# Relative-bias table expansion: smaller DRAM scratch of row copies, one store, and per-head skewed loads from the Pool queue

A Trainium2 kernel in raw Bass, reviewed for correctness before it was run.

## The reference

~~~python
import math
import jax, jax.numpy as jnp
from jax import lax
import numpy as np
D_MODEL = 1024
BATCH = 1
SEQ = 256
DEPTH = 2
N_HEADS = 16
HEAD_DIM = D_MODEL // N_HEADS
NSA_KV_HEADS = 4
NSA_GROUP = N_HEADS // NSA_KV_HEADS
CMP_BLOCK = 32
CMP_STRIDE = 16
CMP_HIDDEN = 256
SEL_BLOCK = 64
SEL_TOPK = 16
WINDOW = 512
NSA_QBLOCK = 64
FOX_QBLOCK = 128
D_FF = int(round(8 * D_MODEL / 3 / 256)) * 256
N_BUCKETS = 32
MAX_DISTANCE = 128
N_A_LAYERS = DEPTH // 2
N_B_LAYERS = DEPTH - N_A_LAYERS
HD = N_HEADS * HEAD_DIM
KVD = NSA_KV_HEADS * HEAD_DIM
NSA_IN = HD + 6 * KVD + 3 * N_HEADS
EPS = 1e-6
NEG_INF = -1e30
SEL_FORCE = 1e4
kernel_name = 'yoco_nsa_fox_macaron_trunk'
def rms_norm(x, g):
    xf = x.astype(jnp.float32)
    y = xf * lax.rsqrt(jnp.mean(xf * xf, axis=-1, keepdims=True) + EPS)
    return (y * g.astype(jnp.float32)).astype(x.dtype)
def swiglu(h, w_in, w_out):
    a, b = jnp.split(h @ w_in, 2, axis=-1)
    return (jax.nn.silu(a) * b) @ w_out
def t5_bucket(dist):
    dist = jnp.maximum(dist, 0)
    max_exact = N_BUCKETS // 2
    scaled = jnp.log(jnp.maximum(dist, 1).astype(jnp.float32) / max_exact) / math.log(MAX_DISTANCE / max_exact)
    large = jnp.minimum(max_exact + (scaled * (N_BUCKETS - max_exact)).astype(jnp.int32), N_BUCKETS - 1)
    return jnp.where(dist < max_exact, dist, large).astype(jnp.int32)
def masked_softmax(logits, mask):
    p = jax.nn.softmax(jnp.where(mask, logits, NEG_INF), axis=-1)
    return jnp.where(mask, p, 0.0)
def compress_blocks(x_kv, pos, w1, w2):
    B, T, G, dh = x_kv.shape
    n_cmp = (T - CMP_BLOCK) // CMP_STRIDE + 1
    idx = np.arange(n_cmp)[:, None] * CMP_STRIDE + np.arange(CMP_BLOCK)[None, :]
    blocks = x_kv[:, idx] + pos[None, None, :, None, :]
    flat = jnp.moveaxis(blocks, 3, 2).reshape(B, n_cmp, G, CMP_BLOCK * dh)
    return jax.nn.silu(flat @ w1) @ w2
def nsa_mixer(h, w_in, cmp_pos, cmp_w1, cmp_w2, rel_bias, w_out):
    B, T, _ = h.shape
    G, R, dh, QB = NSA_KV_HEADS, NSA_GROUP, HEAD_DIM, NSA_QBLOCK
    scale = dh ** -0.5
    q, kc, vc, ks, vs, kw, vw, gl = jnp.split(h @ w_in, [HD + i * KVD for i in range(7)], axis=-1)
    q = q.reshape(B, T, G, R, dh)
    gl = gl.reshape(B, T, G, R, 3)
    kc, vc, ks, vs, kw, vw = (a.reshape(B, T, G, dh) for a in (kc, vc, ks, vs, kw, vw))
    k_cmp = compress_blocks(kc, cmp_pos[0], cmp_w1[0], cmp_w2[0])
    v_cmp = compress_blocks(vc, cmp_pos[1], cmp_w1[1], cmp_w2[1])
    n_cmp = k_cmp.shape[1]
    cmp_start = np.arange(n_cmp) * CMP_STRIDE
    cmp_end = jnp.asarray(cmp_start + CMP_BLOCK - 1)
    n_sel = T // SEL_BLOCK
    k_sel = min(SEL_TOPK, n_sel)
    sel_start = np.arange(n_sel) * SEL_BLOCK
    overlap = jnp.asarray(((cmp_start[:, None] < sel_start[None, :] + SEL_BLOCK)
                           & (cmp_start[:, None] + CMP_BLOCK > sel_start[None, :])).astype(np.float32))
    ks_blk = ks.reshape(B, n_sel, SEL_BLOCK, G, dh).transpose(0, 3, 1, 2, 4)
    vs_blk = vs.reshape(B, n_sel, SEL_BLOCK, G, dh).transpose(0, 3, 1, 2, 4)
    kw_pad = jnp.pad(kw, ((0, 0), (WINDOW, 0), (0, 0), (0, 0)))
    vw_pad = jnp.pad(vw, ((0, 0), (WINDOW, 0), (0, 0), (0, 0)))
    L_win = WINDOW + QB
    tbl_group = rel_bias.reshape(N_BUCKETS, G, R)
    gather_blocks = jax.vmap(jax.vmap(lambda blk, ix: blk[ix]))
    group_bias = jax.vmap(lambda tb, bk: tb[bk], in_axes=(1, 1), out_axes=1)
    blk_id = jnp.arange(n_sel)
    within = jnp.arange(SEL_BLOCK)
    def head_bias(bucket):
        return jnp.moveaxis(rel_bias[bucket], -1, 0).reshape(G, R, *bucket.shape)
    def chunk(i):
        t0 = i * QB
        tpos = t0 + jnp.arange(QB)
        qc = lax.dynamic_slice_in_dim(q, t0, QB, axis=1)
        gc = jax.nn.sigmoid(lax.dynamic_slice_in_dim(gl, t0, QB, axis=1).astype(jnp.float32))
        dist_c = tpos[:, None] - cmp_end[None, :]
        s_c = jnp.einsum('bqgrd,bngd->bgrqn', qc, k_cmp).astype(jnp.float32) * scale + head_bias(t5_bucket(dist_c))
        p_c = masked_softmax(s_c, dist_c >= 0)
        o_c = jnp.einsum('bgrqn,bngd->bqgrd', p_c.astype(v_cmp.dtype), v_cmp)
        imp = jnp.einsum('bgrqn,ns->bgqs', p_c, overlap)
        cur = (tpos // SEL_BLOCK)[:, None]
        forced = (blk_id == 0) | (blk_id == cur) | (blk_id == cur - 1)
        score = jnp.where(blk_id > cur, -SEL_FORCE, imp + jnp.where(forced, SEL_FORCE, 0.0))
        _, sel = lax.top_k(score, k_sel)
        k_g = gather_blocks(ks_blk, sel).reshape(B, G, QB, k_sel * SEL_BLOCK, dh)
        v_g = gather_blocks(vs_blk, sel).reshape(B, G, QB, k_sel * SEL_BLOCK, dh)
        spos = (sel[..., None] * SEL_BLOCK + within).reshape(B, G, QB, k_sel * SEL_BLOCK)
        dist_s = tpos[:, None] - spos
        bias_s = jnp.moveaxis(group_bias(tbl_group, t5_bucket(dist_s)), -1, 2)
        s_s = jnp.einsum('bqgrd,bgqld->bgrql', qc, k_g).astype(jnp.float32) * scale + bias_s
        p_s = masked_softmax(s_s, (dist_s >= 0)[:, :, None])
        o_s = jnp.einsum('bgrql,bgqld->bqgrd', p_s.astype(v_g.dtype), v_g)
        k_w = lax.dynamic_slice_in_dim(kw_pad, t0, L_win, axis=1)
        v_w = lax.dynamic_slice_in_dim(vw_pad, t0, L_win, axis=1)
        kpos = t0 - WINDOW + jnp.arange(L_win)
        dist_w = tpos[:, None] - kpos[None, :]
        mask_w = (dist_w >= 0) & (dist_w < WINDOW) & (kpos >= 0)[None, :]
        s_w = jnp.einsum('bqgrd,blgd->bgrql', qc, k_w).astype(jnp.float32) * scale + head_bias(t5_bucket(dist_w))
        p_w = masked_softmax(s_w, mask_w)
        o_w = jnp.einsum('bgrql,blgd->bqgrd', p_w.astype(v_w.dtype), v_w)
        gc = gc.astype(o_c.dtype)
        o = gc[..., 0:1] * o_c + gc[..., 1:2] * o_s + gc[..., 2:3] * o_w
        return o.reshape(B, QB, HD)
    out = lax.map(chunk, jnp.arange(T // QB))
    return jnp.moveaxis(out, 0, 1).reshape(B, T, HD) @ w_out
def shared_kv(x, g, w_kvf, b_f):
    B, T, _ = x.shape
    k, v, fl = jnp.split(rms_norm(x, g) @ w_kvf, [HD, 2 * HD], axis=-1)
    log_f = jax.nn.log_sigmoid(fl.astype(jnp.float32) + b_f.astype(jnp.float32))
    c = jnp.cumsum(log_f, axis=1)
    return (k.reshape(B, T, N_HEADS, HEAD_DIM), v.reshape(B, T, N_HEADS, HEAD_DIM), c)
def fox_mixer(h, w_q, k, v, c_cum, w_out):
    B, T, _ = h.shape
    QB = FOX_QBLOCK
    scale = HEAD_DIM ** -0.5
    q = (h @ w_q).reshape(B, T, N_HEADS, HEAD_DIM)
    cT = jnp.transpose(c_cum, (0, 2, 1))
    kpos = jnp.arange(T)
    def chunk(i):
        t0 = i * QB
        tpos = t0 + jnp.arange(QB)
        qc = lax.dynamic_slice_in_dim(q, t0, QB, axis=1)
        cq = lax.dynamic_slice_in_dim(cT, t0, QB, axis=2)
        s = jnp.einsum('bqhd,bkhd->bhqk', qc, k).astype(jnp.float32) * scale + cq[..., None] - cT[:, :, None, :]
        p = masked_softmax(s, kpos[None, :] <= tpos[:, None])
        o = jnp.einsum('bhqk,bkhd->bqhd', p.astype(v.dtype), v)
        return o.reshape(B, QB, HD)
    out = lax.map(chunk, jnp.arange(T // QB))
    return jnp.moveaxis(out, 0, 1).reshape(B, T, HD) @ w_out
def setup_inputs(seed: int = 0) -> dict:
    key = jax.random.key(seed)
    ks = jax.random.split(key, 17)
    nrm = jax.random.normal
    f32 = jnp.float32
    x = nrm(ks[0], (BATCH, SEQ, D_MODEL), f32)
    norm_g = 1.0 + 0.05 * nrm(ks[1], (DEPTH, 3, D_MODEL), f32)
    ffn_w_in = nrm(ks[2], (DEPTH, 2, D_MODEL, 2 * D_FF), f32) * D_MODEL ** -0.5
    ffn_w_out = nrm(ks[3], (DEPTH, 2, D_FF, D_MODEL), f32) * D_FF ** -0.5
    nsa_w_in = nrm(ks[4], (N_A_LAYERS, D_MODEL, NSA_IN), f32) * D_MODEL ** -0.5
    nsa_cmp_pos = 0.5 * nrm(ks[5], (N_A_LAYERS, 2, CMP_BLOCK, HEAD_DIM), f32)
    nsa_cmp_w1 = nrm(ks[6], (N_A_LAYERS, 2, CMP_BLOCK * HEAD_DIM, CMP_HIDDEN), f32) * (CMP_BLOCK * HEAD_DIM) ** -0.5
    nsa_cmp_w2 = nrm(ks[7], (N_A_LAYERS, 2, CMP_HIDDEN, HEAD_DIM), f32) * CMP_HIDDEN ** -0.5
    nsa_w_out = nrm(ks[8], (N_A_LAYERS, HD, D_MODEL), f32) * HD ** -0.5
    rel_bias = 0.5 * nrm(ks[9], (N_BUCKETS, N_HEADS), f32)
    kv_norm_g = 1.0 + 0.05 * nrm(ks[10], (D_MODEL,), f32)
    fox_w_kvf = jnp.concatenate([nrm(ks[11], (D_MODEL, 2 * HD), f32) * D_MODEL ** -0.5,
                                 0.1 * nrm(ks[12], (D_MODEL, N_HEADS), f32) * D_MODEL ** -0.5], axis=1)
    fox_b_f = 4.0 + 0.5 * nrm(ks[13], (N_HEADS,), f32)
    fox_w_q = nrm(ks[14], (N_B_LAYERS, D_MODEL, HD), f32) * D_MODEL ** -0.5
    fox_w_out = nrm(ks[15], (N_B_LAYERS, HD, D_MODEL), f32) * HD ** -0.5
    final_g = 1.0 + 0.05 * nrm(ks[16], (D_MODEL,), f32)
    return {'x': x, 'norm_g': norm_g, 'ffn_w_in': ffn_w_in, 'ffn_w_out': ffn_w_out,
            'nsa_w_in': nsa_w_in, 'nsa_cmp_pos': nsa_cmp_pos, 'nsa_cmp_w1': nsa_cmp_w1,
            'nsa_cmp_w2': nsa_cmp_w2, 'nsa_w_out': nsa_w_out, 'rel_bias': rel_bias,
            'kv_norm_g': kv_norm_g, 'fox_w_kvf': fox_w_kvf, 'fox_b_f': fox_b_f,
            'fox_w_q': fox_w_q, 'fox_w_out': fox_w_out, 'final_g': final_g}
def reference(x, norm_g, ffn_w_in, ffn_w_out, nsa_w_in, nsa_cmp_pos, nsa_cmp_w1, nsa_cmp_w2,
              nsa_w_out, rel_bias, kv_norm_g, fox_w_kvf, fox_b_f, fox_w_q, fox_w_out, final_g):
    k_sh = v_sh = c_sh = None
    for l in range(DEPTH):
        if l == N_A_LAYERS:
            k_sh, v_sh, c_sh = shared_kv(x, kv_norm_g, fox_w_kvf, fox_b_f)
        x = x + 0.5 * swiglu(rms_norm(x, norm_g[l, 0]), ffn_w_in[l, 0], ffn_w_out[l, 0])
        h = rms_norm(x, norm_g[l, 1])
        if l < N_A_LAYERS:
            x = x + nsa_mixer(h, nsa_w_in[l], nsa_cmp_pos[l], nsa_cmp_w1[l], nsa_cmp_w2[l], rel_bias, nsa_w_out[l])
        else:
            j = l - N_A_LAYERS
            x = x + fox_mixer(h, fox_w_q[j], k_sh, v_sh, c_sh, fox_w_out[j])
        x = x + 0.5 * swiglu(rms_norm(x, norm_g[l, 2]), ffn_w_in[l, 1], ffn_w_out[l, 1])
    return rms_norm(x, final_g)
_drawn_inputs = setup_inputs
def setup_inputs(seed=0):
    import zlib
    import numpy as np
    out = dict(_drawn_inputs(seed))
    spreads = {}
    factors = {'kv_norm_g': 4.158}
    for name, (base, spread) in spreads.items():
        noise = np.random.default_rng([zlib.crc32(name.encode()), seed]).standard_normal(out[name].shape)
        drawn = base * np.exp(spread * noise) if base else spread * noise
        out[name] = __import__('jax').numpy.asarray(drawn.astype(out[name].dtype))
    for name, factor in factors.items():
        out[name] = (out[name] * factor).astype(out[name].dtype)
    return out
~~~

## The kernel before

This version passed the check below.

Parts that the change does not touch are left out, as marked.

~~~python
import math
from contextlib import ExitStack
import numpy as np
import concourse.bass as bass
from concourse import mybir
F32 = mybir.dt.float32
F32R = mybir.dt.float32r
BF16 = mybir.dt.bfloat16
ALU = mybir.AluOpType
ACT = mybir.ActivationFunctionType
AX = mybir.AxisListType
P = 128
SEQ, D = 256, 1024
NT = SEQ // P
KT = D // P
H, DH = 16, 64
G = 4
KVD = G * DH
DFF = 2816
FC = 256
NJ = DFF // FC
CMP_BLOCK, CMP_STRIDE, CMP_HIDDEN = 32, 16, 256
NCMP = (SEQ - CMP_BLOCK) // CMP_STRIDE + 1
GN = G * NCMP
HN = 8 * NCMP
NB, MAXD = 32, 128
NG = 3 * H
EPS = 1e-6
NEG = -1e30
SCALE = DH ** -0.5
CW = 512
UNIT = 4 * CW
RING = 3
FFN_UNITS = 3 * NJ
U_FFN0 = 0
U_NSA = U_FFN0 + FFN_UNITS
U_CMP = [U_NSA + 6, U_NSA + 10]
U_NSAQ = [U_NSA + 8, U_NSA + 12]
U_NSA_OUT = U_NSA + 14
U_FFN1 = U_NSA_OUT + 4
U_KV = U_FFN1 + FFN_UNITS
U_FFN2 = U_KV + 8
U_FOXQ = U_FFN2 + FFN_UNITS
U_FOX_OUT = U_FOXQ + 4
U_FFN3 = U_FOX_OUT + 4
U_END = U_FFN3 + FFN_UNITS
U_FFN = [U_FFN0, U_FFN1, U_FFN2, U_FFN3]
TURNS = ["ffn0", "nsa", "ffn1", "kv", "ffn2", "fox", "ffn3"]
GAIN = {"ffn0": 0, "nsa": 1, "ffn1": 2, "ffn2": 3, "fox": 4, "ffn3": 5, "kv": 6}
NORMS = ["ffn0", "nsa", "ffn1", "kv", "fox", "ffn3", "final"]
ADDS = ["ffn0", "nsa", "ffn1", "ffn2", "fox", "ffn3"]
TILE0 = ["nsa", "kv", "fox"]
ADD_BEFORE = {"nsa": "ffn0", "ffn1": "nsa", "kv": "ffn1", "fox": "ffn2", "ffn3": "fox", "final": "ffn3"}
# ... lines 54 to 56 left out
CMP_PIECES = [(0, 0), (1, 0), (0, 1), (1, 1)]
# ... lines 58 to 65 left out
def yoco_trunk(nc, x, norm_g, ffn_w_in, ffn_w_out, nsa_w_in, nsa_cmp_pos, nsa_cmp_w1, nsa_cmp_w2,
               nsa_w_out, rel_bias, kv_norm_g, fox_w_kvf, fox_b_f, fox_w_q, fox_w_out, final_g, out):
    ctx = ExitStack()
    with ctx:
        def sb(name, shape, dt=F32):
            return ctx.enter_context(nc.sbuf_tensor(name, shape, dt))
        def ps(name):
            return ctx.enter_context(nc.psum_tensor(name, [P, 512], F32))
        def sem(name):
            return ctx.enter_context(nc.semaphore(name))
# ... lines 76 to 88 left out
        kblk = sb("kblk", [P, 2, 8, SEQ])
        bias = sb("bias", [P, H, SEQ])
        work = sb("work", [P, 3072])
        fhi = sb("fhi", [P, 16, GN], F32R)
# ... lines 93 to 153 left out
        onat = xn[:, :, :].rearrange("p t (h d) -> p t h d", h=H)
        rows = low[0:H, 0:512]
        rfl = rows[:, 0:SEQ]
        raux = rows[:, SEQ:2 * SEQ]
        finalb = work[:, 0:D]
        squares_out = work[:, D:2 * D]
        fexp = work[0:H, 0:SEQ]
        flog = work[0:H, SEQ:2 * SEQ]
        fcor = work[0:H, 2 * SEQ:3 * SEQ]
        frec = work[0:H, 3 * SEQ:4 * SEQ]
        acc = [ps(f"acc{i}") for i in range(4)]
        inb = [ps(f"inb{i}") for i in range(2)]
        tb = [ps(f"tb{i}") for i in range(2)]
        tbanks = [tb[0], tb[1], acc[2], acc[3]]
        s_raw = [sem(f"raw_loaded{s}") for s in range(RING)]
        s_hi = sem("unit_hi")
        s_lo = sem("unit_lo")
        s_used = sem("unit_used")
        s_x = [sem(f"x_loaded{t}") for t in range(NT)]
        s_small = [sem(f"small_loaded{i}") for i in range(4)]
        s_small2 = sem("small_loaded_later")
        s_const = sem("consts")
        s_setup_t = sem("setup_turned")
        s_setup = sem("setup_copied")
        s_rows = sem("bias_rows")
        s_rows_out = sem("bias_rows_stored")
        s_bias = sem("bias_loaded")
        s_biasc = sem("biasc_ready")
        s_sumsq = sem("sumsq")
        s_rms = sem("rms")
        s_rstd = sem("rstd_ready")
        s_rstd_h = sem("rstd_by_head")
        s_tt = sem("turned")
        s_thi = sem("turned_hi")
        s_tlo = sem("turned_lo")
        s_silu = sem("silu_done")
        s_g = sem("hidden_ready")
        s_gt = sem("hidden_turned")
        s_ghi = sem("hidden_hi")
        s_glo = sem("hidden_lo")
        s_in0 = sem("hidden_cols_tile0")
        s_out_bank = sem("ffn_out_bank")
        s_tile0 = sem("tile0_done")
        s_ot = sem("o_turned")
        s_ohi = sem("o_hi")
        s_olo = sem("o_lo")
        s_xadd = sem("x_added")
        s_nat_a = sem("chunk_copied_act")
        s_nat_d = sem("chunk_copied_dve")
        s_rt = sem("round_turned")
        s_ra = sem("round_copied_act")
        s_rd = sem("round_copied_dve")
        s_tailw = sem("small_split")
        s_tail = sem("tail_done")
        s_tailc = sem("gates_copied")
        s_tailt = sem("gates_turned")
        s_half0 = sem("first_half_hi")
        s_half1 = sem("first_half_lo")
        s_gate = sem("gate_ready")
        s_fsum = sem("windows_summed")
        s_fhi = sem("windows_hi")
        s_flo = sem("windows_lo")
        s_hid = sem("cmp_hidden")
        s_hidt = sem("cmp_hidden_turned")
        s_hidc = sem("cmp_hidden_copied")
        s_cmp2 = sem("cmp_out")
        s_kcb = sem("cmp_kv_ready")
        s_sc = sem("cmp_scores")
        s_csh = sem("cmp_shifted")
        s_cexp = sem("cmp_exp")
        s_cp = sem("cmp_probs")
        s_cpt = sem("cmp_probs_turned")
        s_cpc = sem("cmp_probs_copied")
        s_co = sem("cmp_values")
        s_cog = sem("cmp_gated")
        s_qk = sem("scores")
        s_max = sem("max_done")
        s_nmax = sem("negmax_ready")
        s_exp = sem("probs_ready")
        s_pt = sem("probs_turned")
        s_pta = sem("pT_act")
        s_ptd = sem("pT_dve")
        s_pv = sem("values_done")
        s_on = sem("o_gated")
        s_cadd = sem("cmp_added")
        s_oadd = sem("o_added")
        s_fa = sem("fl_abs_ready")
        s_fexp = sem("fl_exp_act")
        s_flog = sem("fl_log")
        s_neg = sem("neg_c_ready")
        s_cst = sem("neg_c_stored")
        s_cb = sem("neg_c_loaded")
        s_ct = sem("c_turned")
        s_cq = sem("c_by_query")
        s_decay = sem("decay_ready")
        s_fg = sem("final_gain")
        s_fin = sem("final_squares")
        s_rfin = sem("final_rstd")
        s_y = sem("y_ready")
        s_ya = sem("y_ready_act")
        s_out = sem("out_stored")
        s_step = sem("dve_step")
        s_pstep = sem("pool_step")
        scratch_b = nc.dram_tensor("bias_rows_dram", [P, H, 512], F32).ap()
        scratch_c = nc.dram_tensor("neg_c_dram", [H, SEQ], F32).ap()
        block = ctx.enter_context(nc.Block())
        @block.sync
        def _(sp):
            def load(u, halves, number=None):
                if number is not None or u >= RING:
                    sp.wait_ge(s_lo, (u if number is None else number) - RING + 1)
                for dst, src in halves:
                    sp.dma_start(dst, src).then_inc(s_raw[u % RING], 16)
            def ffn_in(f, j, half, u):
                w = ffn_w_in[f // 2, f % 2][half * 512:(half + 1) * 512, :]
                w = w.rearrange("(k p) n -> p k n", p=P)
                r = raw[u % RING][:, :].rearrange("p (k n) -> p k n", k=4)
                return [(r[:, :, 0:FC], w[:, :, bass.ds(j * FC, FC)]),
                        (r[:, :, FC:2 * FC], w[:, :, bass.ds(j * FC + DFF, FC)])]
            def ffn_out(f, j, u):
                w = ffn_w_out[f // 2, f % 2]
                r = raw[u % RING][:, :].rearrange("p (k n) -> p k n", k=2)
                return [(r[:, k, :], w[bass.ds(j * FC + k * P, P), :]) for k in range(2)]
            def ffn(f):
                b = U_FFN[f]
                for i in range(2):
                    load(b + i, ffn_in(f, 0, i, b + i))
                    if b + i == 0:
                        sp.dma_start(xs[:, 1, :], x[0, P:2 * P, :]).then_inc(s_x[1], 16)
                with sp.Fori(1, NJ) as j:
                    for i in range(3):
                        u = b + 2 + i
                        halves = ffn_in(f, j, i, u) if i < 2 else ffn_out(f, j - 1, u)
                        load(u, halves, 3 * (j - 1) + max(u, RING))
                u = b + FFN_UNITS - 1
                load(u, ffn_out(f, NJ - 1, u))
            def matrix(w, b, chunks):
                for c, col in enumerate(chunks):
                    for i in range(2):
                        u = b + 2 * c + i
                        wr = w[i * 512:(i + 1) * 512, col:col + CW].rearrange("(k p) n -> p k n", p=P)
                        r = raw[u % RING][:, :].rearrange("p (k n) -> p k n", k=4)
                        load(u, [(r[:, 0:2], wr[:, 0:2]), (r[:, 2:4], wr[:, 2:4])])
            sp.dma_start(xs[:, 0, :], x[0, 0:P, :]).then_inc(s_x[0], 16)
            ffn(0)
            matrix(nsa_w_in[0], U_NSA, [D, D + 2 * KVD, D + 4 * KVD])
            for xk in range(2):
                for i in range(2):
                    u = U_CMP[xk] + i
                    wr = nsa_cmp_w1[0, xk, i * 1024:(i + 1) * 1024, :].rearrange("(k p) n -> p k n", p=P)
                    r = raw[u % RING][:, :].rearrange("p (k n) -> p k n", k=8)
                    load(u, [(r[:, 0:4], wr[:, 0:4]), (r[:, 4:8], wr[:, 4:8])])
                matrix(nsa_w_in[0], U_NSAQ[xk], [xk * CW])
            matrix(nsa_w_out[0], U_NSA_OUT, [0, CW])
            ffn(1)
            matrix(fox_w_kvf, U_KV, [0, CW, 2 * CW, 3 * CW])
            ffn(2)
            matrix(fox_w_q[0], U_FOXQ, [0, CW])
            matrix(fox_w_out[0], U_FOX_OUT, [0, CW])
            ffn(3)
            for t in range(NT):
                for n, done in enumerate([s_y, s_ya]):
                    cols = slice(n * CW, (n + 1) * CW)
                    sp.wait_ge(done, t + 1)
                    sp.dma_start(out[0, t * P:(t + 1) * P, cols], xn[:, t, cols]).then_inc(s_out, 16)
            sp.wait_ge(s_out, 16 * 2 * NT)
        @block.tensor
        def _(pe):
            def turn(name, t):
                for e in range(2):
                    if name == "ffn0":
                        pe.wait_ge(s_x[t], 16)
                    elif name != "ffn2":
                        pe.wait_ge(s_xadd, added(name, t, e))
                    for k in range(4):
                        mm = pe.transpose(tbanks[2 * t + e][:, k * P:(k + 1) * P],
                                          xs[:, t, (4 * e + k) * P:(4 * e + k + 1) * P], ident[:, :])
                    mm.then_inc(s_tt, 1)
            def three(o, lh, ll, rh, rl, start, stop):
                pe.matmul(o, lh, rh, start=start, stop=False, skip_group_check=True)
                pe.matmul(o, lh, rl, start=False, stop=False, skip_group_check=True)
                return pe.matmul(o, ll, rh, start=False, stop=stop, skip_group_check=True)
            def rows4(slot, half, t, o, wait_third=None):
                tok = slice(t * P, (t + 1) * P)
                for k in range(4):
                    if k == 2 and wait_third:
                        pe.wait_ge(*wait_third)
                    kk = 4 * half + k
                    mm = three(o, thi[:, kk, tok], tlo[:, kk, tok], whi[slot][:, k * CW:(k + 1) * CW],
                               wlo[slot][:, k * CW:(k + 1) * CW], kk == 0, kk == KT - 1)
                return mm
            def unit_in(slot, half, banks, need):
                pe.wait_ge(s_lo, need)
                for t in range(NT):
                    mm = rows4(slot, half, t, banks[t][:, :])
                mm.then_inc(s_used, 1)
            def unit(b, c, half, banks):
                u = b + 2 * c + half
                unit_in(u % RING, half, banks, u + 1)
# ... lines 353 to 387 left out
            def out_columns(slot, t, k, n, last=False):
                h_hi, h_lo = (ghi_last, glo_last) if last else (ghi, glo)
                tok = slice(t * P, (t + 1) * P)
                col = slice(k * D + n * CW, k * D + (n + 1) * CW)
                return three(acc[2 * t + n][:, :], h_hi[:, k, tok], h_lo[:, k, tok],
                             whi[slot][:, col], wlo[slot][:, col], False, last and k == 1)
# ... lines 394 to 408 left out
            def ffn(f, following=None):
# ... lines 410 to 416 left out
                for a in acc:
                    pe.matmul(a[:, :], zeros[:, :], zeros[:, :].unsqueeze(1).broadcast_to([32, 4, P]),
                              start=True, stop=False, skip_group_check=True)
                hidden_turn(2 * (n0 + 1))
# ... lines 421 to 457 left out
            def tail(cols):
                for k in range(KT):
                    col = slice(k * cols, (k + 1) * cols)
                    mm = three(acc[2][0:cols, 0:SEQ], gwhi[:, col], gwlo[:, col], thi[:, k, :], tlo[:, k, :],
                               k == 0, k == KT - 1)
# ... lines 463 to 580 left out
            def compress(xk, i):
                u = U_CMP[xk] + i
                pe.wait_ge(s_lo, u + 1)
                for k in range(8):
                    c = 8 * i + k
                    col = slice(k * CMP_HIDDEN, (k + 1) * CMP_HIDDEN)
                    win = slice(c * GN, (c + 1) * GN)
                    mm = three(acc[xk][0:GN, 0:CMP_HIDDEN], win_hi[:, win], win_lo[:, win],
                               whi[u % RING][:, col], wlo[u % RING][:, col], c == 0, c == 15)
# ... lines 590 to 714 left out
        def _(act):
# ... lines 716 to 733 left out
            def rms(name):
                act.wait_ge(s_sumsq, NT * NORMS.index(name) + NT)
                act.activation(ss[:, NT:2 * NT], ss[:, 0:NT], ACT.Sqrt, bias=epst[:, :],
                               scale=1.0 / D).then_inc(s_rms, 1)
            def normed(name):
                act.wait_ge(s_rstd, NORMS.index(name) + 1)
            def turned_half(name, t, e):
                tok = slice(t * P, (t + 1) * P)
                bank = tbanks[2 * t + e]
                act.wait_ge(s_tt, 4 * TURNS.index(name) + 2 * t + e + 1)
# ... lines 744 to 772 left out
            def hidden_last_hi(n, t):
                act.wait_ge(s_gt, n)
                tok = slice(t * P, (t + 1) * P)
                act.copy(ghi_last[:, :, tok],
                         tb[0][:, :].rearrange("p (k n) -> p k n", k=2)[:, :, tok]).then_inc(s_ghi, 1)
# ... lines 778 to 811 left out
            def exps(n):
                act.wait_ge(s_nmax, n + 1)
                for i in range(4):
                    t, h = divmod(i, 2)
                    c0, w = (h * P, P) if t == 0 else (2 * P + h * SEQ, SEQ)
                    act.activation(probs[:, n % 2, c0:c0 + w], probs[:, n % 2, c0:c0 + w], ACT.Exp,
                                   bias=nmx[:, n % 4, i:i + 1],
                                   accum_out=lsum[:, n % 4, i:i + 1]).then_inc(s_exp, 1)
            def pt_copy(n):
# ... lines 821 to 857 left out
            act.mul(kd[:, 0, 0:2].rearrange("p k g u d -> p (k g) u d"),
                    inb[0][:, :].rearrange("p (g d) -> p g d", d=DH).unsqueeze(2)
                    .broadcast_to([P, 8, 2, DH]), rstd[:, 0:1]).then_inc(s_nat_a, 1)
            hi(U_NSA + 4)
            def kv_copy(bank, kind, a, used):
                act.wait_ge(s_used, used)
                act.mul(kd[:, 0, kind], bank[:, 0:KVD].rearrange("p (g d) -> p g d", d=DH).unsqueeze(2)
                        .broadcast_to([P, G, 2, DH]), rstd[:, 0:1])
                act.mul(vd[:, 0, a, :], bank[:, KVD:2 * KVD], rstd[:, 0:1]).then_inc(s_nat_a, 1)
            def even_tokens(r):
# ... lines 868 to 881 left out
            def cmp_hidden_copy(xk):
# ... lines 883 to 888 left out
                for c in range(2):
                    ins = act.copy(hidv[:, c], src[:, c * GN:(c + 1) * GN].rearrange("p (g n) -> p g n", g=G)
                                   .unsqueeze(2).broadcast_to([P, G, 4, NCMP]))
                ins.then_inc(s_hidc, 1)
            even_tokens(0)
# ... lines 894 to 955 left out
            act.wait_ge(s_fexp, 1)
            act.activation(flog, fexp, ACT.Ln, bias=1.0).then_inc(s_flog, 1)
            hi(U_KV + 5)
            act.wait_ge(s_used, U_KV + 4)
# ... lines 960 to 995 left out
            for t in range(NT):
# ... lines 997 to 1000 left out
                act.activation(half_sq[:, NT + t:NT + t + 1], half_sq[:, t:t + 1], ACT.Identity,
                               bias=epst[:, :], scale=1.0 / D).then_inc(s_fin, 1)
                act.wait_ge(s_xadd, added("final", t, 1))
                act.activation(squares_out[:, CW:2 * CW], xs[:, t, CW:2 * CW], ACT.Square,
                               accum_out=ss[:, t:t + 1]).then_inc(s_fin, 1)
                act.wait_ge(s_fin, 3 * t + 3)
                act.activation(ss[:, NT + t:NT + t + 1], ss[:, t:t + 1], ACT.Sqrt,
                               bias=half_sq[:, NT + t:NT + t + 1], scale=1.0 / D).then_inc(s_rms, 1)
                act.wait_ge(s_rfin, t + 1)
                act.mul(xn[:, t, CW:2 * CW], xn[:, t, CW:2 * CW], rstd[:, t:t + 1]).then_inc(s_ya, 1)
        @block.vector
        def _(dve):
# ... lines 1013 to 1031 left out
            def turned_half(name, t, e):
                tok = slice(t * P, (t + 1) * P)
                bank = tbanks[2 * t + e]
                dve.wait_ge(s_thi, 4 * TURNS.index(name) + 2 * t + e + 1)
# ... lines 1036 to 1044 left out
            def o_lo(g, first):
                dve.wait_ge(s_ohi, first + g + 1)
                ks = slice(2 * g, 2 * g + 2)
                dve.tensor_tensor(tlo[:, ks, :].rearrange("p k n -> p (k n)"), inb[1][:, :],
                                  thi[:, ks, :].rearrange("p k n -> p (k n)").bitcast(F32),
# ... lines 1050 to 1069 left out
            def hidden_last_lo(n, t):
                dve.wait_ge(s_ghi, n)
                tok = slice(t * P, (t + 1) * P)
                dve.tensor_tensor(glo_last[:, :, tok], tb[0][:, :].rearrange("p (k n) -> p k n", k=2)[:, :, tok],
                                  ghi_last[:, :, tok].bitcast(F32), ALU.subtract).then_inc(s_glo, 1)
# ... lines 1075 to 1121 left out
            def add_max(n, p, table0):
                for i in (2, 3, 0, 1):
# ... lines 1124 to 1126 left out
                    if t:
                        dst = probs[:, n % 2, 2 * P + h * SEQ:2 * P + (h + 1) * SEQ]
                        src = acc[2 * (n % 2)][:, h * SEQ:(h + 1) * SEQ]
                        tab = bias[:, 2 * p + h, :]
                    else:
                        dst = probs[:, n % 2, h * P:(h + 1) * P]
# ... lines 1133 to 1141 left out
            def output(n, p, branch, direct):
# ... lines 1143 to 1149 left out
                else:
# ... lines 1151 to 1154 left out
                    if n >= 10:
                        dve.wait_ge(s_oadd, n - 9)
                dve.tensor_tensor(dst, o, w[:, :].rearrange("p (t h) -> p t h", t=2).unsqueeze(3)
                                  .broadcast_to([P, 2, 2, DH]), ALU.mult).then_inc(s_on, 1)
            def items(n0, count, pair, table0, branch, between):
                for i in range(count + 1):
# ... lines 1161 to 1193 left out
            dve.tensor_scalar(kd[:, 1, 0:2].rearrange("p k g u d -> p (k g) u d"),
                              inb[1][:, :].rearrange("p (g d) -> p g d", d=DH).unsqueeze(2)
                              .broadcast_to([P, 8, 2, DH]), rstd[:, 1:2], None, ALU.mult).then_inc(s_nat_d, 1)
            lo(U_NSA + 4)
            def kv_copy(bank, kind, a, used):
                dve.wait_ge(s_used, used)
                dve.tensor_scalar(kd[:, 1, kind], bank[:, 0:KVD].rearrange("p (g d) -> p g d", d=DH)
                                  .unsqueeze(2).broadcast_to([P, G, 2, DH]), rstd[:, 1:2], None, ALU.mult)
                dve.tensor_scalar(vd[:, 1, a, :], bank[:, KVD:2 * KVD], rstd[:, 1:2], None, ALU.mult).then_inc(s_nat_d, 1)
            def odd_tokens(r):
# ... lines 1204 to 1207 left out
            def windows(xk):
                dve.wait_ge(s_ra, 2 * xk + 2)
                dve.wait_ge(s_rd, 2 * xk + 2)
                for th in range(2):
                    tok = k2[:, xk].rearrange("p g (n t) -> p t g n", t=8)[:, :, :, th:th + NCMP]
                    pos = posT[:, 16 * xk + 8 * th:16 * xk + 8 * th + 8].unsqueeze(2).unsqueeze(3)
                    ins = dve.tensor_tensor(
                        fsum[:, xk, th * 8 * GN:(th + 1) * 8 * GN].rearrange("p (t g n) -> p t g n", t=8, g=G),
                        tok, pos.broadcast_to([P, 8, G, NCMP]), ALU.add)
                ins.then_inc(s_fsum, 1)
            def window_lo(xk):
# ... lines 1219 to 1251 left out
            def cmp_keys_values():
# ... lines 1253 to 1257 left out
                for e in range(2):
                    v = inb[1][0:HN, 64 + e * DH:64 + (e + 1) * DH].unsqueeze(1).broadcast_to([HN, 8, DH])
                    ins = dve.tensor_tensor(vblk[:, e], v,
                                            blkmask[:, :].unsqueeze(2).broadcast_to([HN, 8, DH]), ALU.mult)
                ins.then_inc(s_kcb, 1)
            pcr = pc.rearrange("p (r n) -> p r n", n=NCMP)
            def cmp_shift():
# ... lines 1265 to 1267 left out
                step(dve.tensor_reduce(cmx[:, :], pcr, AX.X, ALU.max))
                dve.tensor_tensor(pcr, pcr, cmx[:, :].unsqueeze(2).broadcast_to([P, NT * H, NCMP]),
                                  ALU.subtract).then_inc(s_csh, 1)
            def cmp_probs():
                dve.wait_ge(s_cexp, 1)
                step(dve.tensor_reduce(csum[:, :], pcr, AX.X, ALU.add))
                for t in range(NT):
                    ins = dve.tensor_tensor(pc4[:, t], pc4[:, t],
                                            cmask01[:, t, :].unsqueeze(1).broadcast_to([P, H, NCMP]), ALU.mult)
                ins.then_inc(s_cp, 1)
                step(dve.reciprocal(cw[:, :], csum[:, :]))
# ... lines 1279 to 1283 left out
            def cmp_gated(c):
                t, e = CMP_PIECES[c]
                dve.wait_ge(s_co, c + 1)
                if c:
                    dve.wait_ge(s_cadd, c)
                w = cw[:, t * H + 8 * e:t * H + 8 * e + 8].unsqueeze(2).broadcast_to([P, 8, DH])
                dve.tensor_tensor(ctmp, inb[1][:, :].rearrange("p (h d) -> p h d", h=8), w,
                                  ALU.mult).then_inc(s_cog, 1)
            dve.wait_ge(s_bias, 64)
            add_max(0, 0, lambda h: bias[:, h, P:2 * P])
            q_half(10, 2)
            q_half(11, 3)
            cmp_keys_values()
            items(0, 16, lambda i: i % 8, lambda h: bias[:, h, P:2 * P], lambda i: 1 + i // 8,
                  {1: cmp_shift, 3: cmp_probs, 6: lambda: cmp_gated(0), 7: lambda: cmp_gated(1),
                   8: lambda: cmp_gated(2), 9: lambda: cmp_gated(3), 11: lambda: o_lo(0, 0),
# ... lines 1300 to 1311 left out
            dve.tensor_tensor(gwlo[:, 0:KT * H], fl_w[:, :, :].rearrange("p k n -> p (k n)"),
                              gwhi[:, 0:KT * H].bitcast(F32), ALU.subtract).then_inc(s_tailw, 1)
            dve.tensor_copy(rstd_h[:, :, :], rstd[:, :].unsqueeze(2).broadcast_to([P, NT, H])).then_inc(s_rstd_h, 1)
            lo(U_KV + 3)
            dve.wait_ge(s_used, U_KV + 2)
# ... lines 1317 to 1339 left out
            lo(U_KV + 6)
            step(dve.tensor_tensor_scan(rfl, fcor, flog, 0.0, ALU.mult, ALU.add))
            dve.tensor_scalar(raux, rfl, -1.0, None, ALU.mult).then_inc(s_neg, 1)
            for i in range(2, 4):
                upper(12 + i, kblk[DH:P, 1, 2 * i:2 * i + 2, :])
            lo(U_KV + 7)
            dve.wait_ge(s_used, U_KV + 6)
            dve.tensor_scalar(vf[:, 1, 0:CW], inb[1][:, :], rstd[:, 1:2], None, ALU.mult).then_inc(s_nat_d, 1)
            dve.wait_ge(s_ct, 1)
            dve.tensor_copy(cq[:, :, :].rearrange("p t h -> p (t h)"), acc[2][:, 0:NT * H]).then_inc(s_cq, 1)
            lo(U_KV + 8)
            turned("ffn2", 0)
            dve.wait_ge(s_used, U_KV + 8)
            dve.tensor_scalar(vf[:, 1, CW:2 * CW], acc[1][:, :], rstd[:, 1:2], None, ALU.mult).then_inc(s_nat_d, 1)
            lo(U_KV + 9)
            turned("ffn2", 1)
            lo(U_FFN2 + 2)
            ffn(2)
            boundary("fox", U_FOXQ + 1, lambda t: ffn_add(2, t))
            lo(U_FOXQ + 3)
            chunk_q(acc[1], 0, U_FOXQ + 2)
            lo(U_FOXQ + 4)
            q_half(16, 0)
            q_half(17, 1)
            lo(U_FOXQ + 5)
            chunk_q(inb[1], 1, U_FOXQ + 4)
            dve.wait_ge(s_decay, H // 4)
            add_max(16, 0, lambda h: decay0[:, h, :])
            q_half(18, 2)
            q_half(19, 3)
            items(16, 8, lambda i: i, lambda h: decay0[:, h, :], lambda i: None,
                  {3: lambda: o_lo(0, 4), 5: lambda: o_lo(1, 4), 7: lambda: o_lo(2, 4)})
            o_lo(3, 4)
            dve.wait_ge(s_lo, U_FOX_OUT + 3)
            lo(U_FOX_OUT + 3)
            for t in range(NT):
                mixer_add("fox", U_FOX_OUT, 0, t)
            lo(U_FOX_OUT + 4)
            mixer_add("fox", U_FOX_OUT, 1, 0)
            boundary("ffn3", U_FFN3 + 1, lambda t: mixer_add("fox", U_FOX_OUT, 1, t))
            ffn(3)
            dve.wait_ge(s_fg, 16)
            for t in range(NT):
                if t:
                    ffn_add(3, t)
                dve.wait_ge(s_xadd, added("final", t, 1))
                step(dve.tensor_tensor(xn[:, t, :], xs[:, t, :], finalb, ALU.mult))
                dve.wait_ge(s_rms, NORMS.index("final") + t + 1)
                dve.reciprocal(rstd[:, t:t + 1], ss[:, NT + t:NT + t + 1]).then_inc(s_rfin, 1)
                dve.wait_ge(s_rfin, t + 1)
                dve.tensor_scalar(xn[:, t, 0:CW], xn[:, t, 0:CW], rstd[:, t:t + 1], None,
                                  ALU.mult).then_inc(s_y, 1)
        @block.gpsimd
        def _(pool):
            steps = [0]
            def step(ins):
                steps[0] += 1
                ins.then_inc(s_pstep, 1)
                pool.wait_ge(s_pstep, steps[0])
            pool.memset(epst[:, :], EPS)
            step(pool.memset(ident[:, :], 0.0))
            pool.affine_select(out=ident[:, :], in_=ident[:, :], compare_op=ALU.not_equal, fill=1.0, base=0,
                               pattern=[[-1, P]], channel_multiplier=1).then_inc(s_const, 1)
            pool.memset(zeros[:, :], 0.0)
            step(pool.memset(cmask[:, :], 0.0))
            pool.affine_select(out=cmask[:, :], in_=cmask[:, :], compare_op=ALU.is_ge, fill=NEG, base=0,
                               pattern=[[-1, P]], channel_multiplier=1)
            step(pool.memset(cmask01[:, :, :], 1.0))
            for t in range(NT):
                pool.affine_select(out=cmask01[:, t, :], in_=cmask01[:, t, :], compare_op=ALU.is_ge, fill=0.0,
                                   base=t * P - (CMP_BLOCK - 1), pattern=[[-CMP_STRIDE, NCMP]],
                                   channel_multiplier=1)
            step(pool.memset(blkmask[:, :], 1.0))
            step(pool.affine_select(out=blkmask[:, :], in_=blkmask[:, :], compare_op=ALU.is_ge, fill=0.0,
                                    base=0, pattern=[[-NCMP, 8]], channel_multiplier=1))
            pool.affine_select(out=blkmask[:, :], in_=blkmask[:, :], compare_op=ALU.is_ge, fill=0.0,
                               base=NCMP - 1, pattern=[[NCMP, 8]], channel_multiplier=-1)
            pool.memset(kcb[:, :, :, :], 0.0)
            pool.memset(kblk[:, :, :, :], 0.0).then_inc(s_const, 1)
            small = [(gate_w[:, :, :], nsa_w_in[0, :, D + 6 * KVD:].rearrange("(k p) n -> p k n", p=P)),
                     (fl_w[:, :, :], fox_w_kvf[:, 2 * D:].rearrange("(k p) n -> p k n", p=P)),
                     (w2k[:, :, 0, :], nsa_cmp_w2[0, 0].rearrange("(c p) d -> p c d", p=P)),
                     (w2k[:, :, 1, :], nsa_cmp_w2[0, 0].rearrange("(c p) d -> p c d", p=P)),
                     (w2v[:, :, :], nsa_cmp_w2[0, 1].rearrange("(c p) d -> p c d", p=P)),
                     (bf[:, :], fox_b_f.rearrange("(h a) -> h a", a=1))]
            for dst, src in small:
                pool.dma_start(dst, src).then_inc(s_small2, 16)
            pool.wait_ge(s_setup, 2)
            starts = bucket_starts()
            for b in range(NB):
                near, far = starts[b], starts[b + 1] - 1
                pool.tensor_copy(rows[:, SEQ - 1 - far:SEQ - near],
                                 tbT[:, b:b + 1].broadcast_to([H, far - near + 1]))
            pool.memset(rows[:, SEQ:2 * SEQ], NEG).then_inc(s_rows, 1)
            pool.wait_ge(s_rows, 1)
            for i in range(4):
                hs = slice(4 * i, 4 * i + 4)
                pool.dma_start(scratch_b[:, hs, :].rearrange("p h m -> h p m"),
                               rows[hs].unsqueeze(1).broadcast_to([4, P, 512])).then_inc(s_rows_out, 16)
                pool.wait_ge(s_rows_out, 16 * (i + 1))
                pool.dma_start(bias[:, hs, :], bass.AP(tensor=scratch_b.tensor, offset=4 * i * 512 + P - 1,
                                                       ap=[[H * 512 - 1, P], [512, 4], [1, SEQ]])
                               ).then_inc(s_bias, 16)
                pool.wait_ge(s_bias, 16 * (i + 1))
            step(pool.memset(biasc, NEG))
            end = CMP_BLOCK - 1
            pool.tensor_copy(biasc[:, 1], bias[:, :, end:end + (NCMP - 1) * CMP_STRIDE + 1:CMP_STRIDE])
            pool.tensor_copy(biasc[:, 0, :, 0:7],
                             bias[:, :, P + end:P + end + 6 * CMP_STRIDE + 1:CMP_STRIDE]).then_inc(s_biasc, 1)
            def split(u):
                pool.wait_ge(s_raw[u % RING], 32 * (u // RING + 1))
                pool.wait_ge(s_used, u - RING + 1)
                pool.wait_ge(s_hi, u)
                pool.tensor_copy(whi[u % RING][:, :], raw[u % RING][:, :]).then_inc(s_hi, 1)
                pool.wait_ge(s_lo, u)
                pool.wait_ge(s_hi, u + 1)
                pool.tensor_tensor(wlo[u % RING][:, :], raw[u % RING][:, :],
                                   whi[u % RING][:, :].bitcast(F32), ALU.subtract).then_inc(s_lo, 1)
            split(U_NSA_OUT + 2)
            for c, (t, e) in enumerate(CMP_PIECES):
                pool.wait_ge(s_on, 4 * e + 4)
                pool.wait_ge(s_cog, c + 1)
                o = onat[:, t, 8 * e:8 * e + 8, :]
                pool.tensor_tensor(o, o, ctmp, ALU.add).then_inc(s_cadd, 1)
            pool.wait_ge(s_cadd, len(CMP_PIECES))
            for n in range(8, 16):
                pool.wait_ge(s_on, n + 1)
                o = onat[:, :, 2 * (n % 8):2 * (n % 8) + 2, :]
                pool.tensor_tensor(o, o, otmp[:, n % 2], ALU.add).then_inc(s_oadd, 1)
            pool.wait_ge(s_neg, 1)
            pool.dma_start(scratch_c, raux).then_inc(s_cst, 16)
            pool.wait_ge(s_cst, 16)
            pool.dma_start(bias[:, :, :].rearrange("p h n -> p (h n)"),
                           bass.AP(tensor=scratch_c.tensor, offset=0, ap=[[0, P], [1, H * SEQ]])
                           ).then_inc(s_cb, 16)
            pool.wait_ge(s_cb, 16)
            pool.wait_ge(s_cq, 1)
            cmask_h = cmask[:, :].unsqueeze(1).broadcast_to([P, 4, P])
            for h in range(0, H, 4):
                d0, d1 = decay0[:, h:h + 4, :], bias[:, h:h + 4, :]
                step(pool.tensor_tensor(d0, d1[:, :, 0:P], cmask_h, ALU.add))
                pool.tensor_tensor(d0, d0, cq[:, 0, h:h + 4].unsqueeze(2).broadcast_to([P, 4, P]), ALU.add)
                step(pool.tensor_tensor(d1, d1, cq[:, 1, h:h + 4].unsqueeze(2).broadcast_to([P, 4, SEQ]),
                                        ALU.add))
                pool.tensor_tensor(d1[:, :, P:SEQ], d1[:, :, P:SEQ], cmask_h, ALU.add).then_inc(s_decay, 1)
            split(U_FOX_OUT + 2)
            pool.wait_ge(s_on, 24)
            pool.dma_start(finalb, final_g.partition_broadcast(P)).then_inc(s_fg, 16)
_INS = ["x", "norm_g", "ffn_w_in", "ffn_w_out", "nsa_w_in", "nsa_cmp_pos", "nsa_cmp_w1", "nsa_cmp_w2",
        "nsa_w_out", "rel_bias", "kv_norm_g", "fox_w_kvf", "fox_b_f", "fox_w_q", "fox_w_out", "final_g"]
def kernel(**inputs):
    import concourse.bacc as bacc
    from concourse.bass_utils import run_bass_kernel_spmd
    nc = bacc.Bacc("TRN2", target_bir_lowering=False, num_devices=1)
    arrays, args = {}, []
    for name in _INS:
        a = np.ascontiguousarray(inputs[name])
        arrays[f"in_{name}"] = a
        args.append(nc.dram_tensor(f"in_{name}", a.shape, mybir.dt.from_np(a.dtype), kind="ExternalInput").ap())
    out = nc.dram_tensor("out", (1, SEQ, D), F32, kind="ExternalOutput").ap()
    yoco_trunk(nc, *args, out)
    r = run_bass_kernel_spmd(nc, [arrays], core_ids=[0])
    return r.results[0]["out"]
~~~

## The change

The bias table `bias[p, h, s] = row[h, 127 - p + s]` is built by storing the per-head rows to DRAM and reading them back with a skewed access pattern. The new version keeps 16 copies of each row instead of 128, so the store shrinks from 4 MiB to 512 KiB and becomes one DMA. Each load then covers one head: 16 copies, eight partitions per copy with a step of -1. The sixteen loads are issued back to back and Pool waits once for all of them.

~~~diff
--- before.py
+++ after.py
@@ -253,9 +253,9 @@
         s_ya = sem("y_ready_act")
         s_out = sem("out_stored")
         s_step = sem("dve_step")
         s_pstep = sem("pool_step")
-        scratch_b = nc.dram_tensor("bias_rows_dram", [P, H, 512], F32).ap()
+        scratch_b = nc.dram_tensor("bias_rows_dram", [16, H, 512], F32).ap()
         scratch_c = nc.dram_tensor("neg_c_dram", [H, SEQ], F32).ap()
         block = ctx.enter_context(nc.Block())
         @block.sync
         def _(sp):
@@ -1431,17 +1431,16 @@
                 pool.tensor_copy(rows[:, SEQ - 1 - far:SEQ - near],
                                  tbT[:, b:b + 1].broadcast_to([H, far - near + 1]))
             pool.memset(rows[:, SEQ:2 * SEQ], NEG).then_inc(s_rows, 1)
             pool.wait_ge(s_rows, 1)
-            for i in range(4):
-                hs = slice(4 * i, 4 * i + 4)
-                pool.dma_start(scratch_b[:, hs, :].rearrange("p h m -> h p m"),
-                               rows[hs].unsqueeze(1).broadcast_to([4, P, 512])).then_inc(s_rows_out, 16)
-                pool.wait_ge(s_rows_out, 16 * (i + 1))
-                pool.dma_start(bias[:, hs, :], bass.AP(tensor=scratch_b.tensor, offset=4 * i * 512 + P - 1,
-                                                       ap=[[H * 512 - 1, P], [512, 4], [1, SEQ]])
+            pool.dma_start(scratch_b.rearrange("c h m -> h c m"),
+                           rows.unsqueeze(1).broadcast_to([H, 16, 512])).then_inc(s_rows_out, 16)
+            pool.wait_ge(s_rows_out, 16)
+            for h in range(H):
+                pool.dma_start(bias[:, h, :], bass.AP(tensor=scratch_b.tensor, offset=h * 512 + P - 1,
+                                                      ap=[[H * 512 - 8, 16], [-1, 8], [1, SEQ]])
                                ).then_inc(s_bias, 16)
-                pool.wait_ge(s_bias, 16 * (i + 1))
+            pool.wait_ge(s_bias, 16 * H)
             step(pool.memset(biasc, NEG))
             end = CMP_BLOCK - 1
             pool.tensor_copy(biasc[:, 1], bias[:, :, end:end + (NCMP - 1) * CMP_STRIDE + 1:CMP_STRIDE])
             pool.tensor_copy(biasc[:, 0, :, 0:7],
~~~

## The check

The check is the build for the chip, then a run in the instruction-level simulator with its race detector on. The run must end, and the outputs must be finite and agree with the reference within bounds. The ways it can end:

A. it passes
B. a data race: two accesses to the same memory (SBUF, PSUM or DRAM) that nothing orders, a PSUM bank conflict among them
C. a semaphore race: a wait that different increments can meet, or an increment or clear that is not ordered with a wait and can change what the wait sees
D. deadlock or hang: instructions wait on each other for ever, whether the build finds the cycle, the simulator stops, or the run times out
E. NaN or inf turns up in an output or on the way
F. wrong values: finite, but they differ from the reference by more than the check allows
G. a read of memory that was never written or still holds another tile's data, or an access out of bounds
H. the build refuses the kernel: no space, an operand or instruction that the hardware rules do not allow, or a check of the builder such as low-precision accumulation
I. the chip stops the program with an error

## The review, before the run

**Index arithmetic.** The source is `ap=[[H * 512 - 8, 16], [-1, 8], [1, SEQ]]` at `h * 512 + P - 1`. For partition p = 8a + b the address is a·8192 + h·512 + (127 - 8a - b) + s. That is copy a, head h, position 127 - p + s, which is what the old pattern gave. Positions run from 0 to 382, inside a 512 row. The highest address is 15·8184 + 15·512 + 127 + 255 = 130822, below 131072. No index goes negative. Safe.

**Store.** `scratch_b.rearrange("c h m -> h c m")` is [16, 16, 512], and `rows.unsqueeze(1).broadcast_to([H, 16, 512])` has the same shape. The repeated dimension is on the source side only, so each destination element is written once. Safe.

**Scratch write against load.** `pool.wait_ge(s_rows_out, 16)` waits for the only store before any load is issued. The total on `s_rows_out` falls from 64 to 16. The only wait on it in the code shown is Pool's, which was updated. A wait for 64 in the unseen lines would hang.

**Shapes of the loads.** The destination `bias[:, h, :]` is [128, 256] and the source is [16, 8, 256]. Element counts agree and each side walks partitions in the same order. The destination keeps its partitions in dim 0, as the Trainium skill's DMA page requires for an SBUF operand. A builder that insists on equal shapes would refuse this, and the negative step is also new. This is a smaller risk.

**Pool's own use of bias.** `pool.wait_ge(s_bias, 16 * H)` waits for 256, the sum of all sixteen increments. The `biasc` copies that follow are ordered after every load. Safe.

**DVE's use of bias.** This place deserves the least trust. The vector block still holds `dve.wait_ge(s_bias, 64)`, followed by `add_max(0, 0, lambda h: bias[:, h, P:2 * P])`.

In the old code 64 was the full total: four loads of 16, each waited for before the next was issued. Reaching 64 meant every head had landed.

Now the total is 256 and sixteen loads are in flight on one semaphore. The value 64 is a quarter of it. Any four completed loads can supply it, as can partial completions of many loads. The Trainium skill's DMA page says that one queue does not order completions, and that DMAs in flight sharing a semaphore make an intermediate value meaningless. So 64 does not show that head 0 or head 1 has landed, and those are what `add_max(0, …)` reads through `bias[:, 2 * p + h, :]`.

Even if the loads finished in order, 64 would cover heads 0–3 only. The item for pair 2 reads heads 4 and 5.

**Other edges that might rescue it.** Pool passes 256 before it increments `s_biasc`, so a DVE wait on `s_biasc` would order later reads. The natural consumer is `cmp_shift`, which runs as a `between` step inside `items`, after `add_max(0, …)`. No Pool-produced wait is visible on the DVE path before that first read, and the first Pool `split` is `U_NSA_OUT + 2`. In simulated time the loads probably finish during ffn0, so the values may well be right. That is timing, not order, and the race detector judges order.

**B or C.** The wait comes before the reads, and different increments can meet it. A detector that checks semaphores should report that wait first. One that treats the queue's increments as ordered would report unordered accesses to `bias` instead, if nothing else orders the reads of heads 4 to 15.

**Remaining points.** The reuse of `rows` as `rfl` and `raux` stays safe, because every bias load is issued after the store has finished. The later `s_cb` load over `bias` is behind many item waits. dtypes are fp32 throughout and the arithmetic is unchanged. Nothing is left unwritten once all sixteen loads land.

Chances: A 8%, B 27%, C 50%, D 4%, E 1%, F 1%, G 1%, H 7%, I 1%.

Forecast: C.

## The result

The version failed with a semaphore race.

~~~text
SemaphoreRace: DVE (I-4466) waits for semaphore $118 bias_loaded >= 64, which can be met by Pool (I-5448) (incremented it to 16), Pool (I-5449) (incremented it to 32), Pool (I-5450) (incremented it to 48), Pool (I-5451) (incremented it to 64) and also by Pool (I-5460) (incremented it to 208), Pool (I-5461) (incremented it to 224), Pool (I-5462) (incremented it to 240), Pool (I-5463) (incremented it to 256): on hardware the wait may pass after either.
~~~

## The repair

A later version passed the same check. Against the failing version:

~~~diff
--- before.py
+++ after.py
@@ -1283,19 +1283,19 @@
                                        ALU.mult))
             def cmp_gated(c):
                 t, e = CMP_PIECES[c]
                 dve.wait_ge(s_co, c + 1)
                 if c:
                     dve.wait_ge(s_cadd, c)
                 w = cw[:, t * H + 8 * e:t * H + 8 * e + 8].unsqueeze(2).broadcast_to([P, 8, DH])
                 dve.tensor_tensor(ctmp, inb[1][:, :].rearrange("p (h d) -> p h d", h=8), w,
                                   ALU.mult).then_inc(s_cog, 1)
-            dve.wait_ge(s_bias, 64)
+            dve.wait_ge(s_bias, 16 * H)
             add_max(0, 0, lambda h: bias[:, h, P:2 * P])
             q_half(10, 2)
             q_half(11, 3)
             cmp_keys_values()
             items(0, 16, lambda i: i % 8, lambda h: bias[:, h, P:2 * P], lambda i: 1 + i // 8,
                   {1: cmp_shift, 3: cmp_probs, 6: lambda: cmp_gated(0), 7: lambda: cmp_gated(1),
                    8: lambda: cmp_gated(2), 9: lambda: cmp_gated(3), 11: lambda: o_lo(0, 0),
                    13: lambda: o_lo(1, 0), 15: lambda: o_lo(2, 0)})
             o_lo(3, 0)
~~~

## Why

**The fault.** The change replaces four loads with sixteen, all incrementing `s_bias`, and removes the wait between them. Pool's own wait was raised to match (`pool.wait_ge(s_bias, 16 * H)`, which is 256). The second waiter on the semaphore, in the vector block, was left at `dve.wait_ge(s_bias, 64)`.

**Why 64 used to be sound.** Before the change there were four loads, each adding 16, so 64 was the full total. Pool also ran `pool.wait_ge(s_bias, 16 * (i + 1))` after each load, so at most one load was in flight. The value 64 could be reached in only one way, with every head in place.

**How the message comes about.** The loop `for h in range(H)` issues sixteen loads with nothing between them. The tool shows I-5448 raising the count to 16 and I-5463 raising it to 256, sixteen consecutive numbers, so these are the loads for `h` = 0 to 15.

The wait for 64 can be met by I-5448 to I-5451, the loads of heads 0 to 3. The tool also lists I-5460 to I-5463, the loads of heads 12 to 15. Nothing orders the completions, so any four loads can supply the count. The wait therefore does not identify which data has landed, and the tool says it "may pass after either".

**What the wait was meant to protect.** The next line is `add_max(0, 0, lambda h: bias[:, h, P:2 * P])`, which reads heads 0 and 1 (`tab = bias[:, 2 * p + h, :]`). If partial completions of many loads supplied the 64, those reads could run before their loads land. If the loads finished in issue order, 64 would still cover only heads 0 to 3. The call `items(0, 16, lambda i: i % 8, …)` goes on to heads 4 to 15.

**The repair.** It is one line: `dve.wait_ge(s_bias, 16 * H)`. The value 256 is the sum of all sixteen increments, and in the code shown nothing else adds to this semaphore. Only the whole set can meet the wait, so every head of `bias` is written before DVE passes this wait. This cures the fault: the order that the reads need now exists.

The smaller scratch, the single store, the -1 step and the back-to-back loads are all kept, and that version passed. None of them was a fault.

**What the evidence does not settle.** The run stopped on the semaphore. Whether the detector would also have reported unordered accesses to `bias`, or whether the output would have been wrong, was not run. Some DVE lines between this wait and the later items are left out, so another wait may order some of the later reads. None stands between the failing wait and the call of `add_max(0, …)`, but lines 1124 to 1126, inside `add_max`, are left out too.

## On a chip

It could do harm: the Trainium skill's page "DMA: Bandwidth & Descriptors" says DMAs in flight on a shared semaphore can fill a count before a given one has landed, with stale reads observed on trn2. Sixteen loads with four of their sixteen engine increments each would reach 64 with no load complete, and DVE could then read unwritten bias. Whether the loads would in practice finish long before DVE reaches the wait was not run on a chip.

## The review in hindsight

The review named the fault and the letter. The deciding step was to look up the other waiter on `s_bias` after checking Pool's, and to compare its constant with the new total: "Now the total is 256 and sixteen loads are in flight on one semaphore. The value 64 is a quarter of it." It then asked which loads could supply the 64 and named what DVE reads next.

It gave B 27% because a detector might report the reads of `bias` instead. The tool reported the wait itself, as the review expected for a detector that checks semaphores. Its doubt that unequal shapes or the negative step might be refused is closed by the later version, which keeps both and passed.

## What to carry to other kernels

When a change alters how many DMAs increment a semaphore, find every wait on that semaphore on every engine and compare each constant with the new total. A wait for less than the total is sound only if something orders the increments, such as a wait between the DMAs. Removing those waits to let transfers overlap makes every intermediate value ambiguous. Wait for the full sum, or give each transfer in flight its own semaphore.
